# A change to a kernel

A Trainium2 kernel in raw Bass. Each change is traced through the code before it is run; then its result is given, and at the end why.

## The inputs

From the reference program:

~~~python
D_MODEL = 2048
BATCH = 1
SEQ = 256
DEPTH = 1
HEAD_DIM = 64
NSA_WIDTH = D_MODEL // 2
NSA_HEADS = NSA_WIDTH // HEAD_DIM
NSA_KV_HEADS = NSA_HEADS // 4
NSA_KV_WIDTH = NSA_KV_HEADS * HEAD_DIM
CMP_BLOCK = 32
CMP_STRIDE = 16
CMP_HIDDEN = 4 * HEAD_DIM
SEL_BLOCK = 64
SEL_TOPK = 16
WINDOW = 512
Q_BLOCK = 128
SEL_FORCE = 1.0e4
MLSTM_WIDTH = D_MODEL // 4
MLSTM_HEADS = 4
MLSTM_HEAD_DIM = MLSTM_WIDTH // MLSTM_HEADS
MLSTM_CHUNK = 64
MLSTM_CONV = 4
CONV_CHANNELS = D_MODEL // 4
CONV_WIDTH = 31
MIX_WIDTH = NSA_WIDTH + MLSTM_WIDTH + CONV_CHANNELS
IN_SPLITS = (NSA_WIDTH, NSA_KV_WIDTH, NSA_KV_WIDTH, NSA_KV_WIDTH, NSA_KV_WIDTH, NSA_KV_WIDTH, NSA_KV_WIDTH, 3 * NSA_HEADS, MLSTM_WIDTH, MLSTM_WIDTH, MLSTM_WIDTH, MLSTM_WIDTH, MLSTM_HEADS, MLSTM_HEADS, 2 * CONV_CHANNELS)
IN_WIDTH = sum(IN_SPLITS)
N_GROUPS = 4
EXPERTS_PER_GROUP = 8
N_EXPERTS = N_GROUPS * EXPERTS_PER_GROUP
EXPERT_HIDDEN = D_MODEL // 4
TOP_K_INNER = 2
MOE_BLOCK = 128
NORM_EPS = 1e-6
~~~

The reference program's inputs, by name, type and shape:

~~~text
x: float32 [1, 256, 2048]
attn_norm_g: float32 [1, 2048]
w_in: float32 [1, 2048, 5688]
cmp_pos_k: float32 [1, 32, 64]
cmp_w1_k: float32 [1, 2048, 256]
cmp_w2_k: float32 [1, 256, 64]
cmp_pos_v: float32 [1, 32, 64]
cmp_w1_v: float32 [1, 2048, 256]
cmp_w2_v: float32 [1, 256, 64]
nsa_out_g: float32 [1, 1024]
mlstm_conv_w: float32 [1, 4, 1024]
mlstm_conv_b: float32 [1, 1024]
mlstm_i_bias: float32 [1, 4]
mlstm_f_bias: float32 [1, 4]
mlstm_out_g: float32 [1, 512]
conv_w: float32 [1, 31, 512]
conv_b: float32 [1, 512]
conv_ln_g: float32 [1, 512]
conv_ln_b: float32 [1, 512]
w_out: float32 [1, 2048, 2048]
ffn_norm_g: float32 [1, 2048]
router_w_group: float32 [1, 2048, 4]
router_b_group: float32 [1, 4]
router_w_expert: float32 [1, 2048, 32]
router_b_expert: float32 [1, 4, 8]
expert_w_gate: float32 [1, 32, 2048, 512]
expert_w_up: float32 [1, 32, 2048, 512]
expert_w_down: float32 [1, 32, 512, 2048]
final_norm_g: float32 [2048]
~~~

## The kernel

This version passes the check below. Parts that the changes do not touch are left out, as marked.

~~~python
from contextlib import ExitStack
import concourse.bass as bass
import numpy as np
from concourse import mybir
F32 = mybir.dt.float32
I32 = mybir.dt.int32
ALU = mybir.AluOpType
ACT = mybir.ActivationFunctionType
AX = mybir.AxisListType.X
P = 128
T = 256
TT = T // P
# ... lines 13 to 22 left out
E, EG, EI = 32, 4, 8
SLOTS = 64
RING = 6
CHUNKS = 6
BLOCKS = 9
# ... lines 28 to 32 left out
NV = len(STEP)
# ... lines 34 to 169 left out
def build(nc, x, attn_norm_g, w_in, cmp_pos_k, cmp_w1_k, cmp_w2_k, cmp_pos_v, cmp_w1_v, cmp_w2_v, nsa_out_g,
# ... lines 171 to 173 left out
    with ExitStack() as ctx:
        def sb(name, shape, dt=F32, stack=ctx):
            return stack.enter_context(nc.sbuf_tensor(name, shape, dt))
        def sem(name):
            return ctx.enter_context(nc.semaphore(name))
        PS = ctx.enter_context(nc.psum_tensor("PS", [P, 8, 512], F32))
# ... lines 180 to 183 left out
        ones = sb("ones", [P, P])
        upto = sb("upto", [P, P])
        before = sb("before", [P, P])
        small_c = sb("small_c", [P, 8])
        EPS_C, LN_EPS_C, ONE_C, ZERO_C = (small_c[:, i:i + 1] for i in range(4))
# ... lines 189 to 191 left out
        row_id = sb("row_id", [E, 1])
# ... lines 193 to 250 left out
        sg = sb("sg", [P, 4, SLOTS])
# ... lines 252 to 258 left out
        rank_p = sb("rank_p", [P, TT, NV])
        wgt_p = sb("wgt_p", [P, TT, NV])
        rw_t = sb("rw_t", [E, 2 * TT, P])
        perm = sb("perm", [E, NV])
        sort_k = sb("sort_k", [E, 3, NV])
        order_i = sb("order_i", [1, NV], I32)
# ... lines 265 to 269 left out
        ovt = sb("ovt", [E, 7])
        own = sb("own", [E, 3, BLOCKS])
        blk_f = sb("blk_f", [P, 3 * BLOCKS])
        blk_i = sb("blk_i", [1, 3 * BLOCKS + 1], I32)
# ... lines 274 to 282 left out
        lg_t = sg[:, :, :].rearrange("p a b -> p (a b)")
# ... lines 284 to 349 left out
        pv_done = sem("pv_done")
        o_saved = sem("o_saved")
        den_ready = sem("den_ready")
        cmp_shifted = sem("cmp_shifted")
        cmp_exp = sem("cmp_exp")
        x_again = sem("x_again")
        mo_gated = sem("mo_gated")
        osq_ready = sem("osq_ready")
        oms_done = sem("oms_done")
        oroot = sem("oroot")
        attn_out = sem("attn_out")
        out_done = sem("out_done")
        prod_done = sem("prod_done")
        part_added = sem("part_added")
        mix_summed = sem("mix_summed")
        w_summed = sem("w_summed")
        out_added = sem("out_added")
        ffn_ssq = sem("ffn_ssq")
        ffn_root = sem("ffn_root")
        xn_ready = sem("xn_ready")
        xn_turned = sem("xn_turned")
        xnT_ready = sem("xnT_ready")
        logits_done = sem("logits_done")
        logits_turned = sem("logits_turned")
        logits_saved = sem("logits_saved")
        fold_ready = sem("fold_ready")
        route_max = sem("route_max")
        route_exp = sem("route_exp")
        picks_ready = sem("picks_ready")
        counted = sem("counted")
        ranks_done = sem("ranks_done")
        blocks_step = sem("blocks_step")
        blocks_pe = sem("blocks_pe")
        blocks_ready = sem("blocks_ready")
        roww_ready = sem("roww_ready")
        ffn_summed = sem("ffn_summed")
        slots_ready = sem("slots_ready")
        wgt_ready = sem("wgt_ready")
        sort_turned = sem("sort_turned")
        sort_ready = sem("sort_ready")
        sort_spread = sem("sort_spread")
        order_ready = sem("order_ready")
        selw_ready = sem("selw_ready")
        sel_ready = sem("sel_ready")
        g_filled = sem("g_filled")
        g_saved = sem("g_saved")
        w_used = [sem(f"w_used{c}") for c in range(CHUNKS)]
        h_saved = sem("h_saved")
        h_turned_e = sem("h_turned_e")
        silu_done = sem("silu_done")
        hid_ready = sem("hid_ready")
        y_saved_a = sem("y_saved_a")
        y_saved_d = sem("y_saved_d")
        sw_filled = sem("sw_filled")
        sw_saved = sem("sw_saved")
        sc_filled = sem("sc_filled")
        sc_added = sem("sc_added")
        ov_loaded = [sem(f"ov_loaded{c}") for c in range(CHUNKS)]
        ov_step = sem("ov_step")
        ov_sel = sem("ov_sel")
        ov_pe = sem("ov_pe")
        ov_act = sem("ov_act")
        ov_dve = sem("ov_dve")
        ov_end = sem("ov_end")
        ov_left = sem("ov_left")
        fin_ssq = sem("fin_ssq")
        fin_sum = sem("fin_sum")
        fin_rstd = sem("fin_rstd")
        fin_root = sem("fin_root")
        fin_ready = sem("fin_ready")
        fin_scaled = sem("fin_scaled")
        last_loaded = sem("last_loaded")
        last_filled = sem("last_filled")
        last_gained = sem("last_gained")
        stored = sem("stored")
        block = ctx.enter_context(nc.Block())
        w_in_v = w_in[0].rearrange("(k p) n -> p k n", p=P)
        w1_v = {"w1k": cmp_w1_k[0].rearrange("(k p) n -> p k n", p=P),
                "w1v": cmp_w1_v[0].rearrange("(k p) n -> p k n", p=P)}
        wo_heads = w_out[0, 0:1024, :].rearrange("(p g i d) n -> p g d i n", p=2, g=2, i=HPG)
        wo_rest = w_out[0, 1024:2048, :].rearrange("(k p) n -> p k n", p=P)
        ring_flat = ring[:, :, :, :].rearrange("p s k n -> p s (k n)")
        gate_v = expert_w_gate[0].rearrange("e (c p j) n -> e c p (j n)", c=2, j=8)
        up_v = expert_w_up[0].rearrange("e (c p j) n -> e c p (j n)", c=2, j=8)
# ... lines 434 to 458 left out
        for first, _ in OUT_SLOTS:
            slot_total[first] += 16 * OUT_DMAS
            out_at.append(slot_total[first])
        @block.sync
        def _(sp):
# ... lines 464 to 547 left out
            sp.wait_ge(order_ready, 1)
            def overflow():
                sp.wait_ge(blocks_ready, 3)
                wanted = sp.value_load(blk_i[0:1, 3 * BLOCKS:3 * BLOCKS + 1], min_val=0, max_val=BLOCKS)
                with sp.If(wanted > 0):
                    with sp.Fori(0, BLOCKS) as b:
# ... lines 554 to 565 left out
            for n in range(STATIC, E):
                if n == E - 1:
                    overflow()
                e = sp.value_load(order_i[0:1, n:n + 1], min_val=0, max_val=E - 1)
# ... lines 570 to 582 left out
        def _(pool):
            done = [0]
            def step(ins):
                done[0] += 1
                ins.then_inc(const_step, 1)
                pool.wait_ge(const_step, done[0])
# ... lines 589 to 593 left out
            step(pool.memset(ones[:, :], 1.0))
# ... lines 595 to 599 left out
            step(pool.memset(before[:, :], 1.0))
            triangle(before[:, :], -1, 0.0, 1, -1)
# ... lines 602 to 620 left out
            step(pool.iota(row_id[:, :], [[0, 1]], base=0, channel_multiplier=1,
# ... lines 622 to 662 left out
        def _(pe):
            def keep_warm(bank, times, n=14):
                for _ in range(times):
                    pe.matmul(PS[:, bank, 0:n * (EG + E)], ones[:, :],
                              roww[:, 0:n, :].rearrange("p k n -> p (k n)"), start=True, stop=True)
# ... lines 668 to 688 left out
            pe.matmul(PS[:, 0, :], ones[:, :], x1[:, 1, 0:512], start=True, stop=True)
            for k in range(DK):
# ... lines 691 to 695 left out
                if k == 4:
                    pe.wait_ge(rstd_step, 2)
                    pe.wait_ge(hT_even, 2)
                    pe.matmul(PS[:, 4, 0:T], ones[:, :], diag[:, 0, 0:T], start=True, stop=True)\
# ... lines 700 to 715 left out
            def forget_sum():
# ... lines 717 to 719 left out
                pe.matmul(PS[:, 4, 4:8], ones[:, :], ml[:, 3, 0, :], start=True, stop=False)
# ... lines 721 to 734 left out
            def spread_gates():
                pe.wait_ge(diag_ready, 1)
                for t, b in ((0, 4), (1, 7)):
                    mm = pe.matmul(PS[:, b, :], ones[:, :], diag[:, t, :], start=True, stop=True)
# ... lines 739 to 907 left out
            def out_part(v, features, first, last):
# ... lines 909 to 911 left out
                for k in features:
                    if k in (0, 4):
                        pe.wait_ge(attn_out, HPG * (STEPS.index((k // 4, t)) + 1))
                    mm = pe.matmul(PS[:, v, :], mix[:, k, t * P:(t + 1) * P], ring[:, a:b + 1:b - a, k, :],
                                   start=(first and k == features[0]), stop=(last and k == features[-1]))
# ... lines 917 to 992 left out
                    turn_chunk(0)
                if m == 3:
                    route_chunk(1)
                    turn_chunk(2)
                product(m, "t2")
                product(m, "t3")
                if m > 1:
                    route_chunk({2: 0, 3: 2}[m])
                product(m, "s4", range(0, 6))
                if m == 3:
                    turn_chunk(3, (1,))
                product(m, "s4", range(6, 8))
            pe.wait_ge(part_added, 9)
            keep_warm(4, 1, 8)
            turn_chunk(3, (0,))
            keep_warm(4, 1)
            route_chunk(3)
            pe.wait_ge(fold_ready, 1)
            pe.wait_ge(logits_saved, 2)
            for t in range(TT):
                mm = pe.matmul(PS[:, 5, 64 * t:64 * t + EG + E], lg_t[0:64 + EG + E, t * P:(t + 1) * P],
                               fold[0:64 + EG + E, :], start=True, stop=True)
            mm.then_inc(logits_done, 1)
            keep_warm(4, 5)
            pe.wait_ge(picks_ready, 1)
            A = ro[:, 0, :, :]
            pe.matmul(PS[:, 5, 0:E], before[:, :], A[:, 0, :], start=True, stop=True)
            pe.matmul(PS[:, 5, 64:64 + E], ones[:, :], A[:, 0, :], start=True, stop=False)
            pe.matmul(PS[:, 5, 64:64 + E], before[:, :], A[:, 1, :], start=False, stop=True).then_inc(ranks_done, 1)
            for t in range(TT):
                pe.matmul(PS[0:E, 4, 0:1], A[:, t, :], ones[:, 0:1], start=(t == 0), stop=(t == TT - 1))
            for t in range(TT):
                mm = pe.matmul(PS[0:E, 4, 64:64 + E], ones[:, 0:E], A[:, t, :], start=(t == 0), stop=(t == TT - 1))
            mm.then_inc(counted, 1)
            def sort_turn():
                pe.wait_ge(wgt_ready, 1)
                for j, table in enumerate((rank, wgt)):
                    for t in range(TT):
                        mm = pe.transpose(PS[0:E, 5, (2 * j + t) * P:(2 * j + t + 1) * P], table[:, t, :], ident[:, :])
                mm.then_inc(sort_turned, 1)
# ... lines 1033 to 1048 stand in the diff
                if f >= 2:
                    pe.wait_ge(g_saved, n - 1)
                for k in (2 * f, 2 * f + 1):
                    for t in range(TT):
                        mm = pe.matmul(PS[:, 6 + f % 2, (k % 2) * P:(k % 2) * P + rows_of_group(q)], xn[:, t, k, :],
                                       sel[:, t, 0:rows_of_group(q)], start=(t == 0), stop=(t == TT - 1))
                mm.then_inc(g_filled, 1)
            def gate_up(c, part=0, column=0, width=SLOTS, slots=None, bank=0):
                gate_slot, up_slot = (CHUNK_SLOT[c // 2 * 2], CHUNK_SLOT[c // 2 * 2 + 1]) if slots is None else slots
                for j in range(4):
                    x_ = XG[:, part, 4 * c + j, column:column + width]
                    gate = pe.matmul(PS[0:width, bank, :], x_, weight_rows(gate_slot, 4 * (c % 2) + j),
                                     start=(c == 0 and j == 0), stop=(c == 3 and j == 3))
                    up = pe.matmul(PS[64:64 + width, bank, :], x_, weight_rows(up_slot, 4 * (c % 2) + j),
                                   start=(c == 0 and j == 0), stop=(c == 3 and j == 3))
                return gate, up
            def gate_up_small(c, part, column, slots):
                last = []
                for pair in (0, 2):
                    for u in range(2):
                        for j in (pair, pair + 1):
                            r = 64 * u + 32 * (j % 2)
                            mm = pe.matmul(PS[r:r + 32, 0, :], XG[:, part, 4 * c + j, column:column + 32],
                                           weight_rows(slots[u], 4 * (c % 2) + j),
                                           start=(c == 0 and pair == 0), stop=(c == 3 and pair == 2))
                        last.append(mm)
                return last[2:4]
            def hidden_turn(width=SLOTS):
                for k in range(4):
                    h = Hs[:, 256 * (k // 2) + k % 2:256 * (k // 2 + 1):2]
                    if width == 32:
                        mm = pe.matmul(PS[:, 1, k * P:k * P + 64], h, fold4[:, :], start=True, stop=True)
                        continue
                    mm = pe.transpose(PS[:, 1, k * P:(k + 1) * P], h, ident[:, :])
                return mm
            def down(c, width=SLOTS, slot=None):
                slot = CHUNK_SLOT[c] if slot is None else slot
                w = whole(slot).rearrange("p (j n) -> p j n", j=2)
                for j in range(2):
                    k = 2 * (c - 4) + j
# ... lines 1089 to 1250 left out
            def gather_room(q):
                pe.wait_ge(sel_ready, TT * (q + 1))
                pe.wait_ge(sw_saved, q)
                if added_by(added_at(FIRST[q]), 1):
                    pe.wait_ge(sc_added, added_by(added_at(FIRST[q]), 1))
            def gather_all(q):
                gather_room(q)
                for f in range(8):
                    gather(q, f)
            def first_gate_ups(q):
                if q:
                    if FIRST[q] == TWIN:
                        wide = max(s for s in range(TWIN) if WIDTH_AT[s] == SLOTS)
                        pe.wait_ge(y_saved_a, wide + 1)
                        pe.wait_ge(y_saved_d, wide + 1)
                        pe.wait_ge(g_saved, 8 * q + 8)
                        turn_weights(TWIN)
                        twin_gates()
                        gather_room(q + 1)
                        gather(q + 1, 0)
                        gather(q + 1, 1)
                        return
                    left = list(range(4 if q == 1 else 2, 8)) if GATHER_LATE[q - 1] else []
                    if q > 1 and left:
                        gather_room(q)
                    for c in range(4):
                        while left and left[0] < 2 * c + 3:
                            gather(q, left.pop(0))
                        pe.wait_ge(g_saved, 8 * q + 2 * c + 2)
                        if c == 0 and FIRST[q] == TWIN + 1:
                            pe.wait_ge(y_saved_a, TWIN + 1)
                        gate_ups(FIRST[q], c)
                    return
                keep_warm(7, 1, 8)
                pe.wait_ge(sel_ready, TT)
                pe.wait_ge(xn_ready, 4 * TT)
                for f in range(4):
                    gather(0, f)
                for c in range(4):
                    pe.wait_ge(g_saved, 2 * c + 2)
# ... lines 1291 to 1304 stand in the diff
                else:
                    for c in range(4):
                        gate_ups(s, c)
            def next_gather(s):
                q, i = STEP[s]
                if s in (AHEAD, AHEAD + 1):
                    pe.wait_ge(sel_ready, TT * (q + 2))
                    pe.wait_ge(sw_saved, q + 1)
                    pe.wait_ge(sc_added, added_by(added_at(s + 1), 1))
                    for f in range(4 * (s - AHEAD), 4 * (s - AHEAD) + 4):
                        gather(q + 1, f)
                    return
                if i == len(QUADS[q]) - 1 and q + 1 < len(QUADS) and not GATHER_LATE[q]:
                    gather_all(q + 1)
            def overflow():
                wanted = pe.value_load(blk_i[0:1, 3 * BLOCKS:3 * BLOCKS + 1], min_val=0, max_val=BLOCKS)
                with pe.If(wanted > 0):
                    with pe.Fori(0, BLOCKS) as b:
                        with pe.If(wanted > b):
                            pe.wait_ge(ov_sel, b + 1)
                            pe.wait_ge(sc_added, EARLY)
                            pe.wait_ge(sw_saved, len(QUADS) + 1)
                            pe.wait_ge(y_saved_a, NV - 1)
                            pe.wait_ge(y_saved_d, NV - 1)
                            for f in range(8):
                                if f >= 2:
                                    pe.wait_ge(ov_act, b * OV_ACT + (f - 1))
                                for k in (2 * f, 2 * f + 1):
                                    for t in range(TT):
                                        mm = pe.matmul(PS[:, 6 + f % 2, (k % 2) * 256:(k % 2) * 256 + SLOTS],
                                                       xn[:, t, k, :], sel[:, t, 0:SLOTS],
                                                       start=(t == 0), stop=(t == TT - 1))
                                mm.then_inc(ov_pe, 1)
                            for t in range(TT):
                                if t == 0:
                                    pe.wait_ge(ov_act, b * OV_ACT + 7)
                                mm = pe.transpose(PS[:, 6, t * P:(t + 1) * P], selw[:, t, 0:P], ident[:, :])
                            mm.then_inc(ov_pe, 1)
                            pe.wait_ge(ov_act, b * OV_ACT + 8)
                            for c in range(4):
                                pe.wait_ge(ov_loaded[c], b * CHUNK_INC + CHUNK_INC)
                            for c in range(4):
                                _, up = gate_up(c)
                            up.then_inc(ov_pe, 1)
                            pe.wait_ge(ov_act, b * OV_ACT + 10)
                            hidden_turn().then_inc(ov_pe, 1)
                            pe.wait_ge(ov_dve, b * OV_DVE + 1)
                            for c in range(4, 6):
                                pe.wait_ge(ov_loaded[c], b * CHUNK_INC + CHUNK_INC)
                                mm = down(c)
                            mm.then_inc(ov_pe, 1)
                            keep_warm(0, 2)
                            pe.wait_ge(ov_act, b * OV_ACT + 13)
                            for i in range(4):
                                t, cols = i // 2, i % 2
                                if i >= 2:
                                    pe.wait_ge(ov_dve, b * OV_DVE + i)
                                for c in range(2):
                                    mm = pe.matmul(PS[:, OV_BANK[i] + c, :], SW[0:SLOTS, OV_BUF, t * P:(t + 1) * P],
                                                   Y2[0:SLOTS, OV_BUF, (2 * cols + c) * 512:(2 * cols + c + 1) * 512],
                                                   start=True, stop=True)
                                mm.then_inc(ov_pe, 1)
                            pe.wait_ge(ov_end, b + 1)
                            pe.sem_inc(ov_left, 1)
                        with pe.Else():
                            keep_warm(3, 1)
                            pe.sem_inc(ov_pe, OV_PE)
            for s in range(NV):
                if s == STATIC:
                    pe.wait_ge(blocks_ready, 3)
                if s == NV - 1:
                    last_expert(s)
# ... lines 1377 to 1388 stand in the diff
                    gather_room(1)
                    gather(1, 0)
                    gather(1, 1)
                    turned_hidden(s)
                    gather(1, 2)
                    gather(1, 3)
                    downs(s)
                    continue
                turned_hidden(s)
                next_gather(s)
                downs(s)
                if STEP[s][1] == 0 and s != TWIN:
                    turn_weights(s)
                if s == NV - 2:
                    turn_last_weights()
        @block.scalar
        def _(act):
            def load_rows(dst, src, done=par_loaded):
                act.dma_start(dst, src).then_inc(done, 16)
            def at(name, n):
                return prow[PAR[name]:PAR[name] + n, :]
            with nc.allow_non_contiguous_dma(reason="a norm's weights, one column per feature block"):
                load_rows(attn_gc[:, :], attn_norm_g[0].rearrange("(k p) -> p k", p=P), gain_first)
            act_n = [0]
            def step(ins):
                act_n[0] += 1
                ins.then_inc(act_step, 1)
                act.wait_ge(act_step, act_n[0])
            act.wait_ge(consts_ready, 1)
            step(act.activation(st[:, 2:3], EPS_C, ACT.Sqrt, bias=ZERO_C))
            for t in range(TT):
                act.wait_ge(x_loaded[t], 16)
                step(act.activation(hn[:, t, :], x1[:, t, :], ACT.Square, bias=ZERO_C, accum_out=st[:, t:t + 1]))
            act.activation(st[:, 2:4], st[:, 0:2], ACT.Sqrt, bias=EPS_C, scale=1.0 / D).then_inc(rstd_step, 1)
            act.wait_ge(gain_first, 16)
            for k in range(DK):
                if k // 2 % 2:
                    act.wait_ge(h_turned, k // 2 + 1)
                    ins = act.activation(hT[:, k, :], PS[:, 2 + (k // 2) % 6, (k % 2) * T:(k % 2 + 1) * T], ACT.Copy,
                                         scale=attn_gc[:, k:k + 1])
# ... lines 1429 to 1459 left out
            def conv_silu():
                act.wait_ge(mconv_step, 8 * ML_TAPS)
                act.activation(mqk, mqk, ACT.Silu, bias=ZERO_C).then_inc(mconv_out, 1)
            @piece
            def forget_logs():
                act.wait_ge(forget_step, 1)
                act.activation(ml[:, 1, :, :], ml[:, 0, :, :], ACT.Exp, bias=ZERO_C).then_inc(forget_step, 1)
                act.wait_ge(forget_step, 2)
                act.activation(ml[:, 2, :, :], ml[:, 1, :, :], ACT.Ln, bias=ONE_C).then_inc(forget_step, 1)
            @piece
            def ln_std():
                act.wait_ge(ln_step, 3)
                act.activation(pT[:, 0, 0:T], PS[:, 6, 0:T], ACT.Sqrt, bias=LN_EPS_C).then_inc(ln_step, 1)
            @piece
            def conv_result():
                act.wait_ge(ln_step, 5)
                for c in range(CT):
                    act.activation(cacc[:, c, :], cacc[:, c, :], ACT.Silu, bias=par[:, PAR["ln_b"] + c:PAR["ln_b"] + c + 1],
                                   scale=par[:, PAR["ln_g"] + c:PAR["ln_g"] + c + 1]).then_inc(conv_out, 1)
            @piece
            def decays():
                act.wait_ge(gm_ready, 1)
                for h in range(ML_H):
                    act.activation(gmb[:, h, 0, :], gmb[:, h, 0, :], ACT.Exp, bias=ml[:, 7, 0, h:h + 1])\
                        .then_inc(decay_ready, 1)
                    act.activation(gmb[:, h, 1:3, :], gmb[:, h, 1:3, :], ACT.Exp, bias=ml[:, 7, 1, h:h + 1])\
                        .then_inc(decay_ready, 1)
                act.activation(ml[:, 8, :, :], ml[:, 9, :, :], ACT.Exp, bias=ZERO_C).then_inc(decay_ready, 1)
# ... lines 1488 to 1495 left out
            def mlstm_root():
                act.wait_ge(hm_sq, 1)
                act.activation(ml[:, 11, :, :], ml[:, 10, :, :], ACT.Sqrt, bias=EPS_C, scale=1.0 / ML_D)\
# ... lines 1499 to 1517 left out
            def save_unit(u):
# ... lines 1519 to 1527 left out
                elif part == "small":
                    b = b[:, 0:SMALL]
                    step(act.activation(gates[:, i, 0:48], b[:, 0:48], ACT.Sigmoid, bias=ZERO_C))
# ... lines 1531 to 1545 left out
                else:
                    step(act.activation(hid[0:60, 0:256], b[0:60], ACT.Silu, bias=ZERO_C[0:60]))
                    dst, b, f = hid[64:124, 0:256], b[64:124], ACT.Silu
                if f == ACT.Copy:
                    return act.activation(dst, b, f, scale=scale)
                return act.activation(dst, b, f, bias=ZERO_C[0:b.shape[0]] if part != "w1v" else small_c[64:124, 3:4])
# ... lines 1552 to 1564 left out
            def exponents(s, saves):
                p, t = STEPS[s]
                u, w = s % 2, P * (t + 1)
                for i in range(HPG):
                    act.wait_ge(max_ready, HPG * s + i + 1)
                    for g in range(2):
                        for br in range(2):
                            x_ = sc[u][:, g, i, br, 0:w]
                            e = act.activation(x_, x_, ACT.Exp, bias=rs[:, u, 0, g, i, 1 + br:2 + br],
# ... lines 1574 to 1578 left out
                act.activation(sc_c[:, u, :, :, :], sc_c[:, u, :, :, :], ACT.Exp, bias=ZERO_C).then_inc(cmp_exp, 1)
# ... lines 1580 to 1601 left out
            def head_root(s):
                act.wait_ge(oms_done, s + 1)
                act.activation(PS[:, 6 + s % 2, :], PS[:, 6 + s % 2, :], ACT.Sqrt, bias=EPS_C).then_inc(oroot, 1)
# ... lines 1605 to 1616 left out
            act.activation(mo[:, :, :], mo[:, :, :], ACT.Sigmoid, bias=ZERO_C).then_inc(mo_gated, 1)
# ... lines 1618 to 1630 left out
            for v in range(4 * TT):
# ... lines 1632 to 1640 left out
                act.activation(Hs[:, :], x1[:, t, m * 512:(m + 1) * 512], ACT.Square,
                               bias=ZERO_C, accum_out=ssq[:, t, m:m + 1]).then_inc(ffn_ssq, 1)
            act.wait_ge(ffn_summed, 1)
            act.activation(st[:, 8:10], st[:, 6:8], ACT.Sqrt, bias=EPS_C, scale=1.0 / D).then_inc(ffn_root, 1)
# ... lines 1645 to 1650 left out
            act.activation(rt[:, 10, :], rt[:, 9, :], ACT.Exp, bias=ZERO_C).then_inc(route_exp, 1)
            act.activation(ro[:, 7, :, 0:EG], ro[:, 6, :, 0:EG], ACT.Exp, bias=ZERO_C).then_inc(route_exp, 1)
# ... lines 1653 to 1669 left out
            def twin_gated():
                act.wait_ge(w_used[2], TWIN + 1)
                act.activation(Hs[:, :], PS[:, 0, :], ACT.Silu, bias=ZERO_C).then_inc(silu_done, 1)
            def gated(s):
# ... lines 1674 to 1676 left out
                act.activation(sg[:, :, 0:WIDTH_AT[s]], HT[:, :, 0:WIDTH_AT[s]], ACT.Silu, bias=ZERO_C)\
# ... lines 1678 to 1693 left out
                    mm.then_inc(y_saved_a, 1)
                    return
                act.activation(Y2[r:r + WIDTH_AT[s], buf, 0:1024],
                               PS[0:WIDTH_AT[s], 2:4, :].rearrange("p a b -> p (a b)"), ACT.Copy).then_inc(y_saved_a, 1)
            def weights(q):
                act.wait_ge(sw_filled, q + 1)
                rows = rows_of_group(q)
                act.activation(SW[0:rows, q % 2, :], PS[0:rows, 6, 0:T], ACT.Copy).then_inc(sw_saved, 1)
            def gathered(q, steps=range(8)):
                for f in steps:
                    act.wait_ge(g_filled, 8 * q + f + 1)
                    save_gather(q, f)
            def overflow():
                act.wait_ge(blocks_ready, 3)
                wanted = act.value_load(blk_i[0:1, 3 * BLOCKS:3 * BLOCKS + 1], min_val=0, max_val=BLOCKS)
                with act.If(wanted > 0):
                    with act.Fori(0, BLOCKS) as b:
                        with act.If(wanted > b):
                            for f in range(8):
                                act.wait_ge(ov_pe, b * OV_PE + (f + 1))
                                save_overflow(f)
                            act.wait_ge(ov_pe, b * OV_PE + 9)
                            act.activation(SW[0:64, OV_BUF, :], PS[0:64, 6, 0:T], ACT.Copy).then_inc(ov_act, 1)
                            act.wait_ge(ov_pe, b * OV_PE + 10)
                            act.activation(Hs[:, :], PS[:, 0, :], ACT.Copy).then_inc(ov_act, 1)
                            act.wait_ge(ov_pe, b * OV_PE + 11)
                            act.activation(sg[:, :, :], HT[:, :, 0:SLOTS], ACT.Silu, bias=ZERO_C).then_inc(ov_act, 1)
                            act.wait_ge(ov_pe, b * OV_PE + 12)
                            for half in range(2):
                                act.activation(Y2[0:64, OV_BUF, 1024 * half:1024 * (half + 1)],
                                               PS[64 * half:64 * half + 64, 2:4, :].rearrange("p a b -> p (a b)"),
                                               ACT.Copy).then_inc(ov_act, 1)
                            act.wait_ge(ov_end, b + 1)
                            act.sem_inc(ov_left, 1)
                        with act.Else():
                            act.sem_inc(ov_act, OV_ACT)
            for s in range(NV):
                q, i = STEP[s]
                if s == NV - 1:
# ... lines 1733 to 1738 stand in the diff
                    gathered(q + 1, range(2))
                    result(s)
                    gathered(q + 1, range(2, 8))
                    continue
                hidden(s)
                if s == FIRST[1] - 1:
                    gathered(1, range(2))
                    gated(s)
                    gathered(1, range(2, 4))
                    result(s)
                    gathered(1, range(4, 8))
                    continue
                gated(s)
                if s == 0:
                    weights(0)
                last = i == len(QUADS[q]) - 1 and q + 1 < len(QUADS)
                if s in (AHEAD, AHEAD + 1):
                    gathered(q + 1, range(4 * (s - AHEAD), 4 * (s - AHEAD) + 4))
                elif last and not GATHER_LATE[q]:
                    gathered(q + 1)
                if s == NV - 1:
                    last_result(0)
                    continue
                result(s)
                if i == 0 and q:
                    weights(q)
                if s == NV - 2:
                    act.wait_ge(sw_filled, len(QUADS) + 1)
                    act.activation(last_sw, PS[:, 6, 0:T], ACT.Copy).then_inc(sw_saved, 1)
                if last and GATHER_LATE[q]:
                    gathered(q + 1)
            step(act.activation(st[:, 12:13], EPS_C, ACT.Sqrt, bias=ZERO_C))
            square = XG[:, :, :, :].rearrange("p a k n -> p (a k n)")
            def last_square(n, src, total):
                act.activation(square[:, 1024 * n:1024 * (n + 1)], src, ACT.Square, bias=ZERO_C, accum_out=total)\
                    .then_inc(fin_ssq, 1)
            def last_root(t):
                act.wait_ge(fin_ssq, 3 + t)
                act.wait_ge(fin_sum, 1)
                act.activation(st[:, 12 + t:13 + t], ssq[:, t, 1:2], ACT.Sqrt, bias=st[:, 10 + t:11 + t], scale=1.0 / D)\
# ... lines 1779 to 1794 left out
        def _(dve):
            dve_n = [0]
            def step(ins):
                dve_n[0] += 1
                ins.then_inc(dve_step, 1)
                dve.wait_ge(dve_step, dve_n[0])
# ... lines 1801 to 1837 left out
            for j in range(TAPS):
                for c in range(CT):
# ... lines 1840 to 1842 left out
                    else:
                        dve.wait_ge(conv_step, CT * (j - 1) + c + 1)
                        ins = dve.scalar_tensor_tensor(out=cacc[:, c, :], in0=src, scalar=w, in1=cacc[:, c, :],
                                                       op0=ALU.mult, op1=ALU.add)
                    ins.then_inc(conv_step, 1)
            def key_taps(first, last):
                for j in range(first, last):
                    for c in range(8):
# ... lines 1851 to 1854 left out
                        else:
                            dve.wait_ge(mconv_step, 8 * (j - 1) + c + 1)
                            ins = dve.scalar_tensor_tensor(out=mqk[:, c, :], in0=src, scalar=w, in1=mqk[:, c, :],
# ... lines 1858 to 1883 left out
            for t in range(TT):
                ins = dve.tensor_tensor(diag[:, t, :].rearrange("p (h s) -> p h s", h=ML_H),
# ... lines 1886 to 1900 left out
            for b, name in enumerate(("pos_k", "pos_v")):
                pos = par[:, PAR[name]:PAR[name] + CMP_J].unsqueeze(2).broadcast_to([P, CMP_J, 60])
                ins = dve.tensor_tensor(blk[:, b, :, :], blk[:, b, :, :], pos, ALU.add)
# ... lines 1904 to 2075 left out
            for m in (1, 2, 3):
# ... lines 2077 to 2085 left out
                for t in range(TT):
                    ins = dve.tensor_tensor(quarters[:, t, :, :], of[1].unsqueeze(1).broadcast_to([P, 2, 256]),
# ... lines 2088 to 2152 left out
            def add_scattered(n):
# ... lines 2154 to 2157 left out
                first = not added_by_part(n, t, cols)
                if first:
# ... lines 2160 to 2165 left out
                if first:
# ... lines 2167 to 2176 left out
            def select(q):
                table = rank_p if q else rank
                for t in range(TT):
                    for v, col, n, w in runs(q):
                        ins = dve.tensor_tensor(
# ... lines 2182 to 2188 left out
            def weigh(q):
                table = wgt_p if q else wgt
                dve.wait_ge(sel_ready, TT * (q + 1))
                for t in range(TT):
                    for v, col, n, w in runs(q):
                        ins = dve.tensor_tensor(
                            selw[:, t, col:col + n * w].rearrange("p (a b) -> p a b", a=n),
                            selw[:, t, col:col + n * w].rearrange("p (a b) -> p a b", a=n),
                            table[:, t, v:v + n].unsqueeze(2).broadcast_to([P, n, w]), ALU.mult)
                ins.then_inc(selw_ready, 1)
            dve.wait_ge(slots_ready, 1)
            select(0)
            made = [0]
            def listed(ins):
                made[0] += 1
                ins.then_inc(blocks_step, 1)
                dve.wait_ge(blocks_step, made[0])
            n_tok, more, first, end, key, place, cap = (ovt[:, i:i + 1] for i in range(7))
            dve.wait_ge(counted, 1)
            dve.wait_ge(slots_ready, 2)
            count_c, count_r = PS[0:E, 4, 0:1], PS[0:E, 4, 64:64 + E]
            dyn = E - STATIC
            step(dve.scalar_tensor_tensor(out=key, in0=count_c, scalar=SORT_MUL, in1=SORT_TIE, op0=ALU.mult, op1=ALU.add))
            step(dve.scalar_tensor_tensor(out=sort_k[:, 0, 0:E], in0=count_r, scalar=32.0, in1=countdown[0:E, :],
                                          op0=ALU.mult, op1=ALU.add))
            step(dve.tensor_scalar(sort_k[:, 1, 0:dyn], sort_k[:, 0, 0:dyn], key, None, ALU.is_gt))
            step(dve.tensor_reduce(place, sort_k[:, 1, 0:dyn], AX, ALU.add))
            step(dve.tensor_tensor(place, place, SORT_ADD, ALU.add))
            step(dve.tensor_scalar(perm[:, :], rank_at[:, :], place, None, ALU.is_equal))
            step(dve.tensor_tensor(sort_k[:, 2, :], perm[:, :], width_at[:, :], ALU.mult))
            step(dve.tensor_reduce(cap, sort_k[:, 2, :], AX, ALU.add))
            listed(dve.tensor_tensor(n_tok, count_c, cap, ALU.subtract))
            listed(dve.tensor_scalar(more, n_tok, 0.0, None, ALU.is_gt))
            for r in (1, 2):
                listed(dve.scalar_tensor_tensor(out=more, in0=n_tok, scalar=float(r * SLOTS), in1=more,
                                                op0=ALU.is_gt, op1=ALU.add))
            dve.wait_ge(route_exp, 2)
            step(dve.tensor_reduce(rt[:, 3, :], ro[:, 7, :, 0:EG], AX, ALU.add))
            step(dve.reciprocal(rt[:, 4, :], rt[:, 3, :]))
            step(dve.tensor_scalar(rt[:, 5, :], rt[:, 10, :], 1.0, None, ALU.add))
            step(dve.reciprocal(rt[:, 6, :], rt[:, 5, :]))
            step(dve.tensor_tensor(rt[:, 7, :], rt[:, 4, :], rt[:, 6, :], ALU.mult))
            step(dve.tensor_tensor(rt[:, 8, :], rt[:, 7, :], rt[:, 10, :], ALU.mult))
            step(dve.tensor_tensor(ro[:, 5, :, :], one1, wide(7, E), ALU.mult))
            step(dve.tensor_tensor(ro[:, 10, :, :], one2, wide(8, E), ALU.mult))
            dve.tensor_tensor(wgt[:, :, :], ro[:, 5, :, :], ro[:, 10, :, :], ALU.add).then_inc(wgt_ready, 1)
            dve.wait_ge(wgt_ready, 1)
# ... lines 2236 to 2249 stand in the diff
                                            op0=ALU.is_lt, op1=ALU.mult))
            listed(dve.tensor_scalar(own[:, 1, :], number, first, float(SLOTS), ALU.subtract, ALU.mult))
            listed(dve.tensor_scalar(own[:, 1, :], own[:, 1, :], cap, 1.0, ALU.add, ALU.add))
# ... lines 2253 to 2263 stand in the diff
                wanted = dve.value_load(blk_i[0:1, 3 * BLOCKS:3 * BLOCKS + 1], min_val=0, max_val=BLOCKS)
                with dve.If(wanted > 0):
                    with dve.Fori(0, BLOCKS) as b:
                        with dve.If(wanted > b):
                            e = dve.value_load(blk_i[0:1, bass.ds(b, 1)], min_val=0, max_val=E - 1)
                            for t in range(TT):
                                dve.scalar_tensor_tensor(out=sel[:, t, 0:SLOTS], in0=slot_id[:, :],
                                                         scalar=blk_f[:, bass.ds(b + BLOCKS, 1)],
                                                         in1=rank[:, t, bass.ds(e, 1)].broadcast_to([P, SLOTS]),
                                                         op0=ALU.add, op1=ALU.is_equal).then_inc(ov_step, 1)
                            dve.wait_ge(ov_step, b * (TT + 1) + TT)
                            for t in range(TT):
                                ins = dve.tensor_tensor(selw[:, t, 0:SLOTS], sel[:, t, 0:SLOTS],
                                                        wgt[:, t, bass.ds(e, 1)].broadcast_to([P, SLOTS]), ALU.mult)
                            ins.then_inc(ov_step, 1)
                            dve.wait_ge(ov_step, b * (TT + 1) + TT + 1)
                            dve.tensor_tensor(sel[:, :, 0:SLOTS], sel[:, :, 0:SLOTS],
                                              st[:, 8:10].unsqueeze(2).broadcast_to([P, TT, SLOTS]), ALU.mult)\
                                .then_inc(ov_sel, 1)
                            dve.wait_ge(ov_act, b * OV_ACT + 11)
                            dve.tensor_tensor(hTe[:, :, 0:SLOTS], HT[:, :, SLOTS:2 * SLOTS], sg[:, :, :], ALU.mult)\
                                .then_inc(ov_dve, 1)
                            for i in range(4):
                                dve.wait_ge(ov_pe, b * OV_PE + (13 + i))
                                y = x1[:, i // 2, (i % 2) * 1024:(i % 2 + 1) * 1024]
                                dve.tensor_tensor(y, PS[:, OV_BANK[i]:OV_BANK[i] + 2, :].rearrange("p a b -> p (a b)"), y,
                                                  ALU.add).then_inc(ov_dve, 1)
                            dve.wait_ge(ov_dve, b * OV_DVE + OV_DVE)
                            dve.sem_inc(ov_end, 1)
                        with dve.Else():
                            dve.sem_inc(ov_dve, OV_DVE)
                            dve.sem_inc(ov_sel, 1)
                            dve.sem_inc(ov_step, TT + 1)
                            dve.sem_inc(ov_end, 1)
            def last_result(half):
                dve.wait_ge(w_used[4 + half], NV)
                if half:
                    dve.wait_ge(sc_filled, NG - 1)
                dve.tensor_copy(last_y[64:128, :], PS[64:128, 2 + half, :]).then_inc(y_saved_d, 1)
            for s in range(NV):
# ... lines 2304 to 2320 left out
                else:
                    up = w if w == 32 else SLOTS
                    dve.tensor_tensor(hTe[:, :, 0:w], HT[:, :, up:up + w], sg[:, :, 0:w], ALU.mult).then_inc(hid_ready, 1)
# ... lines 2324 to 2395 left out
~~~

## The check

Each version is built for the chip and then run in the instruction-level simulator with its race detector on. The run must end, and the outputs must be finite and agree with the reference within bounds. A version can fail by a data race, a semaphore race, a deadlock, NaN or inf, wrong values, a read of memory that it has not written, or a refusal by the build. The simulator fills memory that was never written with NaN and refuses most reads of bytes that still belong to an earlier tile.

## Change 1, to the kernel above

~~~diff
--- before.py
+++ after.py
@@ -1033,16 +1033,17 @@
             def sort_spreads():
                 pe.wait_ge(sort_ready, 1)
                 for j in range(2 * TT):
-                    pe.matmul(PS[:, 4, 64 * j:64 * j + NV], rw_t[:, j, :], perm[:, :], start=True, stop=True)
-                pe.matmul(PS[0:1, 4, 256:256 + NV], row_id[:, :], perm[:, :], start=True, stop=True)\
-                    .then_inc(sort_spread, 1)
+                    mm = pe.matmul(PS[:, 4, 64 * j:64 * j + NV], rw_t[:, j, :], perm[:, :], start=True, stop=True)
+                mm.then_inc(sort_spread, 1)
+            def order_row():
+                pe.matmul(PS[0:1, 3, 256:256 + NV], row_id[:, :], perm[:, :], start=True, stop=True)
             def block_starts():
                 pe.wait_ge(blocks_step, 4)
-                pe.matmul(PS[0:E, 5, 0:1], before[0:E, 0:E], ovt[:, 1:2], start=True, stop=True)\
+                pe.matmul(PS[0:E, 3, 0:1], before[0:E, 0:E], ovt[:, 1:2], start=True, stop=True)\
                     .then_inc(blocks_pe, 1)
             def block_lists():
                 pe.wait_ge(blocks_step, 12)
-                pe.matmul(PS[:, 5, 64:64 + 3 * BLOCKS], ones[0:E, :], own[:, :, :].rearrange("e a b -> e (a b)"),
+                pe.matmul(PS[:, 3, 64:64 + 3 * BLOCKS], ones[0:E, :], own[:, :, :].rearrange("e a b -> e (a b)"),
                           start=True, stop=True).then_inc(blocks_pe, 1)
             def gather(q, f):
                 n = 8 * q + f
@@ -1291,14 +1292,12 @@
                     gate_ups(0, c)
                     if c == 1:
                         sort_turn()
-                        gather(0, 4)
-                        gather(0, 5)
-                        sort_spreads()
-                        gather(0, 6)
+                        order_row()
                         block_starts()
-                        gather(0, 7)
-                    if c == 2:
+                        for f in range(4, 8):
+                            gather(0, f)
                         block_lists()
+                sort_spreads()
             def gates_of(s):
                 if STEP[s][1] == 0:
                     first_gate_ups(STEP[s][0])
@@ -1377,12 +1376,11 @@
                     continue
                 gates_of(s)
                 if s == 0:
-                    keep_warm(3, 1)
                     pe.wait_ge(h_saved, 1)
                     pe.wait_ge(slots_ready, 4)
                     hidden_turn(WIDTH_AT[s]).then_inc(h_turned_e, 1)
                     turn_weights(s)
-                    keep_warm(3, 1)
+                    keep_warm(7, 1)
                     downs(s)
                     continue
                 if s == FIRST[1] - 1:
@@ -1733,6 +1731,7 @@
                     overflow()
                 if s == 0:
                     gathered(0)
+                    step(act.activation(sg[:, 0, 0:1], ZERO_C, ACT.Silu, bias=ZERO_C))
                 if s == TWIN:
                     weights(q)
                     twin_gated()
@@ -2236,14 +2235,10 @@
             weigh(0)
             dve.wait_ge(sort_turned, 1)
             dve.tensor_copy(rw_t[:, :, :].rearrange("e a b -> e (a b)"), PS[0:E, 5, :]).then_inc(sort_ready, 1)
-            dve.wait_ge(sort_spread, 1)
-            spread_t = PS[:, 4, 0:256].rearrange("p (a t n) -> p a t n", a=2, t=TT)
-            dve.tensor_copy(order_i[:, :], PS[0:1, 4, 256:256 + NV]).then_inc(order_ready, 1)
-            step(dve.tensor_copy(rank_p[:, :, :], spread_t[:, 0, :, 0:NV]))
-            step(dve.tensor_copy(wgt_p[:, :, :], spread_t[:, 1, :, 0:NV]))
             dve.wait_ge(blocks_pe, 1)
+            dve.tensor_copy(order_i[:, :], PS[0:1, 3, 256:256 + NV]).then_inc(order_ready, 1)
             number = slot_id[0:E, 0:BLOCKS]
-            listed(dve.tensor_copy(first, PS[0:E, 5, 0:1]))
+            listed(dve.tensor_copy(first, PS[0:E, 3, 0:1]))
             listed(dve.tensor_tensor(end, first, more, ALU.add))
             listed(dve.tensor_scalar(own[:, 0, :], number, first, None, ALU.is_ge))
             listed(dve.scalar_tensor_tensor(out=own[:, 2, :], in0=number, scalar=end, in1=own[:, 0, :],
@@ -2253,11 +2248,15 @@
             listed(dve.tensor_tensor(own[:, 1, :], own[:, 1, :], own[:, 2, :], ALU.mult))
             listed(dve.tensor_scalar(own[:, 0, :], own[:, 2, :], row_id[:, :], None, ALU.mult))
             dve.wait_ge(blocks_pe, 2)
-            lists = PS[:, 5, 64:64 + 3 * BLOCKS]
+            lists = PS[:, 3, 64:64 + 3 * BLOCKS]
             dve.tensor_copy(blk_f[:, :], lists).then_inc(blocks_ready, 1)
             dve.tensor_copy(blk_i[:, 0:3 * BLOCKS], lists[0:1, :]).then_inc(blocks_ready, 1)
             step(dve.tensor_reduce(blk_n[:, :], lists[0:1, 2 * BLOCKS:3 * BLOCKS], AX, ALU.add))
             dve.tensor_copy(blk_i[:, 3 * BLOCKS:3 * BLOCKS + 1], blk_n[:, :]).then_inc(blocks_ready, 1)
+            dve.wait_ge(sort_spread, 1)
+            spread_t = PS[:, 4, 0:256].rearrange("p (a t n) -> p a t n", a=2, t=TT)
+            step(dve.tensor_copy(rank_p[:, :, :], spread_t[:, 0, :, 0:NV]))
+            step(dve.tensor_copy(wgt_p[:, :, :], spread_t[:, 1, :, 0:NV]))
             def overflow():
                 dve.wait_ge(blocks_ready, 3)
                 dve.wait_ge(sw_filled, len(QUADS) + 1)
~~~

### Trace

1. The diff, in order.
 - `sort_spreads`: four matmuls into bank 4. The increment of `sort_spread` moves to the fourth, and the row matmul leaves.
 - `order_row` (new): writes `PS[0:1, 3, 256:256+NV]` from `row_id` and `perm`, with no wait of its own.
 - `block_starts` and `block_lists`: outputs move from bank 5 to bank 3.
 - First gate loop, c = 1: `sort_turn`, `order_row`, `block_starts`, gathers 4 to 7, `block_lists`. `sort_spreads` follows c = 3.
 - s = 0 on the tensor queue: one `keep_warm(3, 1)` is dropped, the other becomes bank 7.
 - Scalar queue: a Silu into `sg[:, 0, 0:1]` after `gathered(0)`.
 - Vector queue: `order_i` is copied after `blk` wait 1, from bank 3. `first` and `lists` come from bank 3. The `sort_spread` wait and the `rank_p`/`wgt_p` copies move after the block lists.

2. `order_row` lost the wait `pe.wait_ge(sort_ready, 1)`. Is `perm` written by then? `sort_turn` just before it has `pe.wait_ge(wgt_ready, 1)`. The vector queue writes `perm` inside `step(...)`, which waits for completion, and only afterwards issues the sum with `.then_inc(wgt_ready, 1)`. So `perm` has landed. `row_id` is a `step` of the pool's constants and was an operand of the same matmul. K = 32, M = 1, N = NV is legal, and columns 256 to 256+NV stay in the 512 of one bank.

3. `order_row` carries no increment. What tells the vector engine it has finished? `dve.wait_ge(blocks_pe, 1)` precedes the copy to `order_i`, and `blocks_pe` rises on the `block_starts` matmul issued after `order_row`. The Trainium skill's TensorE page states that MATMULs start and complete in program order, so value 1 covers both.

4. Does `start=True` of `block_starts` destroy the order row in the same bank and quadrant? The skill's PSUM page says `first_mm` clears bits over the bank, not data. Columns 0, 64 to 90 and 256 onward are disjoint, and each is a single-matmul group with no later accumulation. The values survive.

5. Collision in bank 3 between vector reads and `block_lists`. Count `blocks_step`: `n_tok` 1, `more` 2, r = 1 and 2 give 3 and 4. Then `first` 5, `end` 6, `own0` 7, `own2` 8, `own1` 9, `own1` with `cap` 10, `own1` times `own2` 11, `own2` times `row_id` 12. `pe.wait_ge(blocks_step, 12)` is met by exactly the last. The `order_i` copy is issued before `first` on a strict FIFO engine, and seven waited vector instructions separate it from 12, so both bank 3 reads are over. `block_starts` waits 4, met before `wgt_ready`, so `ovt[:, 1:2]` is final.

6. Old contents of bank 3: can an engine still be reading them when `order_row` writes? `out_part` used banks `v`, and chunk transposes used banks in lines left out. The routing chain consumes the summed x and the transposed chunks: the logits need the saved transposes, `picks_ready` needs the logits, and `wgt_ready` comes after those on the vector queue. Any scalar copy feeding a logit is therefore complete. The lines of `turn_chunk` are omitted, but the printed chain covers consumers.

7. Who writes bank 3 while the vector engine reads `lists`? After `block_lists` come `gate_ups(0, 2)`, `gate_ups(0, 3)` (bank 0), `sort_spreads` (bank 4), `hidden_turn` (bank 1), `turn_weights(0)`, read by the scalar engine from bank 6. The two `keep_warm(3, 1)` that would have collided are gone. `downs(0)` needs `hTe`, written with `.then_inc(hid_ready, 1)` after every list copy and after `rank_p`/`wgt_p` on the vector queue. The bodies of `downs` and `turn_weights` are left out; whether either warms bank 3 before its wait is not visible.

8. `keep_warm(7, 1)` writes 14 × 36 = 504 columns of bank 7. Is gather 7 still being saved? The c = 3 trip has `pe.wait_ge(g_saved, 2 * c + 2)`, value 8, so all eight saves of group 0 are done. Gather 8 onward comes later on the same queue.

9. Hang hunt. Tensor queue: gather 4 waits `g_saved` 3, gather 7 waits 6. The scalar queue serves these in `gathered(0)`, needing only `g_filled`. `block_lists` waits 12; the vector queue reaches it after `sort_turned`, then `blocks_pe` 1, both issued earlier by the tensor queue. Next the vector queue waits `blocks_pe` 2, then `sort_spread` 1. The latter comes after c = 3, which needs chunk loads and `g_saved` 8, neither produced by the waiting vector tail. `sort_spreads` waits `sort_ready`, raised before `blocks_pe` is awaited. The queue `sp` waits `order_ready`, which no longer depends on the late spread. No cycle appears.

10. Bank 4 reuse: `count_c` and `count_r` are read before `wgt_ready`, long before `sort_spreads`. Bank 5: `rw_t` is copied with `sort_ready`; whether its next visible writer is `downs(0)` is not settled by the printed lines. The sort copy no longer shares bank 5 with block work.

11. `rank_p` and `wgt_p` moved later; is any read ahead of them? `select(q)` and `weigh(q)` use them only for q ≥ 1, and only `select(0)` and `weigh(0)` precede. Both copies are `step`s, so a later call sees them. `order_i` readers wait `order_ready`; `blk_i` readers wait `blocks_ready` 3.

12. The Silu into `sg`: `lg_t` is a view of `sg`, read by the fold matmuls. `g_filled` 8 follows those on the tensor queue, and `gathered(0)` waited for it. The logits' own writes precede `logits_saved`. `gated(0)` overwrites the column after the `step` wait, and `hTe` reads it only afterward. The extra `act_step` is counted in `act_n`; any other queue's absolute wait on it is not shown.

13. Weighing: no fault stands in the printed lines. The riskiest new access is the vector engine's read of bank 3 beside tensor writes; `pe.wait_ge(blocks_step, 12)` closes it on one side and `hid_ready` before the down products on the other, with the residue in the omitted bodies. The forecast is a pass.

Verdict before the run: it passes the check (chance of passing: 84 in 100).

### Result

The version passed the check.

## Why change 1 passed

A near version failed with a data race:

~~~text
PsumBankConflict: PSUM bank conflict (core 0): DVE READ(PS) and the earlier PE WRITE(PS) both use PSUM bank 4, partitions 0-31, and nothing orders them: the earlier instruction is PE instruction #1514 and engine DVE is only synchronized with PE instructions through #1513.
Prior Instruction I-3138 :  PE Matmult wait:S[blocks_step]>=4 out=[dt.float32@PS_set+2348:[[4096, 32], [1, 1]]] in=[dt.float32@ovt_set+1:[[7, 32], [1, 1]], dt.float32@before_set:[[128, 32], [1, 32]]] start_tensor_calc=True stop_tensor_calc=True tile_size=(32, 32) tile_position=(0, 0)  update:S[blocks_pe]++1
[cut]
~~~

From that version to this one (the hunks that bear on the fault; 2 others are left out):

~~~diff
--- before.py
+++ after.py
@@ -1038,13 +1037,12 @@
                 mm.then_inc(sort_spread, 1)
             def order_row():
-                pe.matmul(PS[0:1, 4, 256:256 + NV], row_id[:, :], perm[:, :], start=True, stop=True)\
-                    .then_inc(order_turned, 1)
+                pe.matmul(PS[0:1, 3, 256:256 + NV], row_id[:, :], perm[:, :], start=True, stop=True)
             def block_starts():
                 pe.wait_ge(blocks_step, 4)
-                pe.matmul(PS[0:E, 4, 300:301], before[0:E, 0:E], ovt[:, 1:2], start=True, stop=True)\
+                pe.matmul(PS[0:E, 3, 0:1], before[0:E, 0:E], ovt[:, 1:2], start=True, stop=True)\
                     .then_inc(blocks_pe, 1)
             def block_lists():
                 pe.wait_ge(blocks_step, 12)
-                pe.matmul(PS[:, 4, 320:320 + 3 * BLOCKS], ones[0:E, :], own[:, :, :].rearrange("e a b -> e (a b)"),
+                pe.matmul(PS[:, 3, 64:64 + 3 * BLOCKS], ones[0:E, :], own[:, :, :].rearrange("e a b -> e (a b)"),
                           start=True, stop=True).then_inc(blocks_pe, 1)
             def gather(q, f):
@@ -2238,9 +2236,8 @@
             dve.wait_ge(sort_turned, 1)
             dve.tensor_copy(rw_t[:, :, :].rearrange("e a b -> e (a b)"), PS[0:E, 5, :]).then_inc(sort_ready, 1)
-            dve.wait_ge(order_turned, 1)
-            dve.tensor_copy(order_i[:, :], PS[0:1, 4, 256:256 + NV]).then_inc(order_ready, 1)
             dve.wait_ge(blocks_pe, 1)
+            dve.tensor_copy(order_i[:, :], PS[0:1, 3, 256:256 + NV]).then_inc(order_ready, 1)
             number = slot_id[0:E, 0:BLOCKS]
-            listed(dve.tensor_copy(first, PS[0:E, 4, 300:301]))
+            listed(dve.tensor_copy(first, PS[0:E, 3, 0:1]))
             listed(dve.tensor_tensor(end, first, more, ALU.add))
             listed(dve.tensor_scalar(own[:, 0, :], number, first, None, ALU.is_ge))
@@ -2252,5 +2249,5 @@
             listed(dve.tensor_scalar(own[:, 0, :], own[:, 2, :], row_id[:, :], None, ALU.mult))
             dve.wait_ge(blocks_pe, 2)
-            lists = PS[:, 4, 320:320 + 3 * BLOCKS]
+            lists = PS[:, 3, 64:64 + 3 * BLOCKS]
             dve.tensor_copy(blk_f[:, :], lists).then_inc(blocks_ready, 1)
             dve.tensor_copy(blk_i[:, 0:3 * BLOCKS], lists[0:1, :]).then_inc(blocks_ready, 1)
~~~

The easiest break was the copy to `order_i`. `order_row()` and `block_starts()` issue back to back and write one bank in the quadrant of partitions 0-31, so a copy released by the first can read while the second writes.

The near version did this. Its copy waited only for `order_turned`. The message names PE instruction #1514, waiting `S[blocks_step]>=4` and writing `PS_set+2348`, which is 4 × 512 + 300, the `block_starts` column. DVE was synchronized only through #1513, likely `order_row`. The message does not name the reader; the `order_i` copy fits.

Here `dve.wait_ge(blocks_pe, 1)` stands before the copy. Matmuls complete in program order (TensorE page), so value 1 covers both writes. The next bank 3 write, `block_lists`, is held by `pe.wait_ge(blocks_step, 12)`, after both reads.

Moving to bank 3 also separates the list reads from `sort_spreads`, which writes bank 4 after only `sort_ready`. In the near version that pair may be unordered too: both use bank 4, but the place of the `sort_spreads` call there is not printed and the message does not report it.

The deciding rule, in the message and the PSUM page, is that two engines' accesses to one bank and quadrant need an order, even at disjoint columns.

On a chip. No chip run of this version is shown, and a pass in the simulator leaves that open.

The trace in hindsight. The forecast was right. Steps 3 and 5 decided it: `blocks_pe` 1 covers `order_row` and `block_starts`, and `blocks_step` 12 holds `block_lists`. Step 3 asked only whether the row was finished, but the same wait removes the near version's bank conflict.

Recounted: `blocks_step` reaches 4, then 5 to 12 through eight listed instructions; lists fill columns 64 to 90; 14 × 36 = 504; gathers 4 and 7 wait for 3 and 6.

Steps 6, 7, 10 and 12 rested on left-out lines: earlier readers of bank 3, the bodies of `downs` and `turn_weights`, the bank 5 doubt whether "its next visible writer is `downs(0)`", and absolute waits on `act_step`. The pass settles these doubts for the checker only.

To carry over. When small matmul results are packed into one PSUM bank and read one by one, check that each read waits for the last write already allowed to issue into that bank and quadrant, and that the next write waits for the read; disjoint columns do not help.
